# A change to a kernel

A Trainium2 kernel in raw Bass for eight cores. Each change is traced through the code before it is run; then its result is given, and at the end why.

## The reference

~~~python
import jax, jax.numpy as jnp
from jax import lax
import numpy as np
D_MODEL = 1024
BATCH = 8
SEQ = 4096
DEPTH = 2
N_EVEN = (DEPTH + 1) // 2
N_ODD = DEPTH // 2
EPS = 1e-6
A_WIDTH = D_MODEL // 2
CONV_WIDTH = 3
B_WIDTH = D_MODEL // 2
HG_HEADS = 4
HG_DK = B_WIDTH // HG_HEADS
HG_DV = B_WIDTH // HG_HEADS
HG_CHUNK = 64
IN0_SIZES = (A_WIDTH, A_WIDTH, A_WIDTH, B_WIDTH, B_WIDTH, B_WIDTH, B_WIDTH)
IN0_COLS = sum(IN0_SIZES)
IN0_SPLITS = tuple(int(s) for s in np.cumsum(IN0_SIZES)[:-1])
GM_WIDTH = D_MODEL
GM_GROUPS = 4
GM_CHUNK = 128
D_FF = 4 * D_MODEL
kernel_name = "hybrid_conv_hgrn2_gmlp_adaln"
def rmsnorm(x, g):
    xf = x.astype(jnp.float32)
    inv = lax.rsqrt(jnp.mean(xf * xf, axis=-1, keepdims=True) + EPS)
    return (xf * inv).astype(x.dtype) * g
def layernorm(x, g, b):
    xf = x.astype(jnp.float32)
    mu = jnp.mean(xf, axis=-1, keepdims=True)
    xc = xf - mu
    inv = lax.rsqrt(jnp.mean(xc * xc, axis=-1, keepdims=True) + EPS)
    return (xc * inv).astype(x.dtype) * g + b
def ada_modulation(c, w, b):
    m = jnp.einsum('bd,de->be', jax.nn.silu(c), w) + b
    return jnp.split(m[:, None, :], 6, axis=-1)
def short_conv_mixer(gate_b, gate_c, h, w_conv, b_conv):
    z = gate_c * h
    s = z.shape[1]
    zp = jnp.pad(z, ((0, 0), (CONV_WIDTH - 1, 0), (0, 0)))
    conv = b_conv
    for tap in range(CONV_WIDTH):
        conv = conv + zp[:, tap:tap + s, :] * w_conv[tap]
    return gate_b * conv
def hgrn2_mixer(q, f_logit, i, g, lower_bound, gain):
    f32 = jnp.float32
    bsz, s, _ = q.shape
    n_chunks = s // HG_CHUNK
    lb = lower_bound.astype(f32)
    f = lb + (1.0 - lb) * jax.nn.sigmoid(f_logit.astype(f32))
    log_f = jnp.log(f)
    k = 1.0 - f
    def to_chunks(t, d):
        return t.reshape(bsz, n_chunks, HG_CHUNK, HG_HEADS, d).transpose(1, 0, 3, 2, 4)
    qc = to_chunks(q.astype(f32), HG_DK)
    kc = to_chunks(k, HG_DK)
    lfc = to_chunks(log_f, HG_DK)
    vc = to_chunks(i.astype(f32), HG_DV)
    causal = jnp.tril(jnp.ones((HG_CHUNK, HG_CHUNK), dtype=bool))[:, :, None]
    def step(state, inp):
        qb, kb, lfb, vb = inp
        cum = jnp.cumsum(lfb, axis=2)
        o_inter = jnp.einsum('bhck,bhkv->bhcv', qb * jnp.exp(cum), state)
        diff = cum[:, :, :, None, :] - cum[:, :, None, :, :]
        decay = jnp.exp(jnp.where(causal, diff, -jnp.inf))
        scores = jnp.einsum('bhtk,bhtsk,bhsk->bhts', qb, decay, kb)
        o_intra = jnp.einsum('bhts,bhsv->bhtv', scores, vb)
        last = cum[:, :, -1:, :]
        k_dec = kb * jnp.exp(last - cum)
        new_state = (jnp.exp(last[:, :, 0, :])[..., None] * state
                     + jnp.einsum('bhck,bhcv->bhkv', k_dec, vb))
        return new_state, o_inter + o_intra
    s0 = jnp.zeros((bsz, HG_HEADS, HG_DK, HG_DV), f32)
    _, o = lax.scan(step, s0, (qc, kc, lfc, vc))
    o = o.transpose(1, 0, 3, 2, 4).reshape(bsz, s, HG_HEADS, HG_DV)
    o = o * lax.rsqrt(jnp.mean(o * o, axis=-1, keepdims=True) + EPS)
    o = o.reshape(bsz, s, HG_HEADS * HG_DV) * gain.astype(f32) * jax.nn.silu(g.astype(f32))
    return o.astype(q.dtype)
def spatial_gating_mixer(z, ln_g, ln_b, w_s, b_s):
    u, v = jnp.split(z, 2, axis=-1)
    v = layernorm(v, ln_g, ln_b)
    bsz, s, e = v.shape
    vc = v.reshape(bsz, s // GM_CHUNK, GM_CHUNK, GM_GROUPS, e // GM_GROUPS)
    mask = jnp.tril(jnp.ones((GM_CHUNK, GM_CHUNK), dtype=w_s.dtype))
    w = w_s * mask
    mixed = jnp.einsum('gts,bnsgd->bntgd', w, vc) + b_s.T[None, None, :, :, None]
    return u * mixed.reshape(bsz, s, e)
def setup_inputs(seed: int = 0) -> dict:
    key = jax.random.key(seed)
    ks = jax.random.split(key, 24)
    nrm = jax.random.normal
    D = D_MODEL
    inp = {}
    inp["x"] = nrm(ks[0], (BATCH, SEQ, D), jnp.float32)
    inp["c"] = nrm(ks[1], (BATCH, D), jnp.float32)
    inp["ada_w"] = nrm(ks[2], (DEPTH, D, 6 * D), jnp.float32) * D ** -0.5
    inp["ada_b"] = nrm(ks[3], (DEPTH, 6 * D), jnp.float32) * 0.02
    inp["norm_mix_g"] = 1.0 + 0.02 * nrm(ks[4], (DEPTH, D), jnp.float32)
    inp["norm_ffn_g"] = 1.0 + 0.02 * nrm(ks[5], (DEPTH, D), jnp.float32)
    inp["w_in0"] = nrm(ks[6], (N_EVEN, D, IN0_COLS), jnp.float32) * D ** -0.5
    inp["conv_w"] = nrm(ks[7], (N_EVEN, CONV_WIDTH, A_WIDTH), jnp.float32) * CONV_WIDTH ** -0.5
    inp["conv_b"] = 0.02 * nrm(ks[8], (N_EVEN, A_WIDTH), jnp.float32)
    inp["hg_lb"] = 0.5 * nrm(ks[9], (DEPTH + 1, B_WIDTH), jnp.float32)
    inp["hg_gain"] = 1.0 + 0.02 * nrm(ks[10], (N_EVEN, B_WIDTH), jnp.float32)
    inp["w_out0"] = nrm(ks[11], (N_EVEN, A_WIDTH + B_WIDTH, D), jnp.float32) * (A_WIDTH + B_WIDTH) ** -0.5
    inp["w_in1"] = nrm(ks[12], (N_ODD, D, 2 * GM_WIDTH), jnp.float32) * D ** -0.5
    inp["b_in1"] = 0.02 * nrm(ks[13], (N_ODD, 2 * GM_WIDTH), jnp.float32)
    inp["gm_ln_g"] = 1.0 + 0.02 * nrm(ks[14], (N_ODD, GM_WIDTH), jnp.float32)
    inp["gm_ln_b"] = 0.02 * nrm(ks[15], (N_ODD, GM_WIDTH), jnp.float32)
    inp["gm_ws"] = nrm(ks[16], (N_ODD, GM_GROUPS, GM_CHUNK, GM_CHUNK), jnp.float32) * GM_CHUNK ** -0.5
    inp["gm_bs"] = 1.0 + 0.02 * nrm(ks[17], (N_ODD, GM_GROUPS, GM_CHUNK), jnp.float32)
    inp["w_out1"] = nrm(ks[18], (N_ODD, GM_WIDTH, D), jnp.float32) * GM_WIDTH ** -0.5
    inp["w_ff1"] = nrm(ks[19], (DEPTH, D, D_FF), jnp.float32) * D ** -0.5
    inp["w_ff2"] = nrm(ks[20], (DEPTH, D_FF, D), jnp.float32) * D_FF ** -0.5
    inp["final_g"] = 1.0 + 0.02 * nrm(ks[21], (D,), jnp.float32)
    return inp
def reference(x, c, ada_w, ada_b, norm_mix_g, norm_ffn_g, w_in0, conv_w, conv_b,
              hg_lb, hg_gain, w_out0, w_in1, b_in1, gm_ln_g, gm_ln_b, gm_ws, gm_bs,
              w_out1, w_ff1, w_ff2, final_g):
    lower_bounds = jnp.cumsum(jax.nn.softmax(hg_lb.astype(jnp.float32), axis=0), axis=0)
    for layer in range(DEPTH):
        sh1, sc1, g1, sh2, sc2, g2 = ada_modulation(c, ada_w[layer], ada_b[layer])
        h = rmsnorm(x, norm_mix_g[layer]) * (1.0 + sc1) + sh1
        j = layer // 2
        if layer % 2 == 0:
            p = jnp.einsum('bsd,de->bse', h, w_in0[j])
            a_b, a_c, a_h, b_q, b_f, b_i, b_g = jnp.split(p, IN0_SPLITS, axis=-1)
            y_a = short_conv_mixer(a_b, a_c, a_h, conv_w[j], conv_b[j])
            y_b = hgrn2_mixer(b_q, b_f, b_i, b_g, lower_bounds[layer], hg_gain[j])
            y = jnp.einsum('bse,ed->bsd', jnp.concatenate([y_a, y_b], axis=-1), w_out0[j])
        else:
            z = jax.nn.gelu(jnp.einsum('bsd,de->bse', h, w_in1[j]) + b_in1[j])
            y = spatial_gating_mixer(z, gm_ln_g[j], gm_ln_b[j], gm_ws[j], gm_bs[j])
            y = jnp.einsum('bse,ed->bsd', y, w_out1[j])
        x = x + g1 * y
        h = rmsnorm(x, norm_ffn_g[layer]) * (1.0 + sc2) + sh2
        hid = jnp.square(jax.nn.relu(jnp.einsum('bsd,df->bsf', h, w_ff1[layer])))
        x = x + g2 * jnp.einsum('bsf,fd->bsd', hid, w_ff2[layer])
    return rmsnorm(x, final_g)
~~~

## The kernel

This version passes the check below. Parts that the changes do not touch are left out, as marked.

~~~python
import contextlib
import numpy as np
import concourse.bass as bass
import concourse.mybir as mybir
from concourse.bass_utils import run_bass_kernel_spmd
F32 = mybir.dt.float32
BF16 = mybir.dt.bfloat16
AF = mybir.ActivationFunctionType
ALU = mybir.AluOpType
D = 1024
S = 4096
TT = 512
NT = S // TT
# ... lines 14 to 17 left out
V_NMG = 104
V_NFG = 120
V_CONVW = 136
# ... lines 21 to 23 left out
V_BIN1U = 168
V_FING = 176
V_LNG = 184
V_LNB = 192
NVEC = 256
R_BV = 0
R_LNB = 1024
R_BS = 2048
R_FG = 2560
NROW = 3584
C_ID = 0
C_MBD = 128
C_TRIL = 256
# ... lines 37 to 40 left out
T_GELU = "gelu_apprx_tanh_and_others"
# ... lines 42 to 44 left out
    def __init__(self, name, lo=-1, hi=-1):
# ... lines 46 to 48 left out
        self.lo = lo
# ... lines 50 to 57 left out
        self.last = None
class Op:
    __slots__ = ("i", "q", "fn", "cost", "dsem", "table", "nbytes", "preds", "succs", "npred", "key", "end", "tok",
                 "known", "ready")
class Prog:
# ... lines 63 to 69 left out
        self.key_shift = 0
    def dsem(self):
        d = DSem(self.stack.enter_context(self.nc.semaphore("d%d" % len(self.dsems))), len(self.dsems))
        self.dsems.append(d)
        return d
    def buf(self, name, lo, size):
        b = Buf(name, lo, lo + size)
        for o in self.ranged:
            if o.lo < b.hi and b.lo < o.hi:
                b.over.append(o)
                o.over.append(b)
        self.ranged.append(b)
        return b
    def op(self, q, fn, reads=(), writes=(), cost=0.1, dsem=None, table=None, nbytes=0, after=()):
        o = Op()
        o.i = len(self.ops)
# ... lines 86 to 91 stand in the diff
                if x.w is not None:
                    preds.add(x.w)
        for b in writes:
            if b.w is not None:
                preds.add(b.w)
            preds.update(b.r)
            for x in b.over:
                if x.w is not None:
                    preds.add(x.w)
                preds.update(x.r)
        if dsem is not None:
            if dsem.last is not None:
                preds.add(dsem.last)
            dsem.last = o.i
# ... lines 106 to 128 left out
    def schedule(self):
# ... lines 130 to 136 left out
        table = None
# ... lines 138 to 141 left out
        while left:
# ... lines 143 to 173 left out
            if o.dsem is not None:
# ... lines 175 to 198 left out
    def place_waits(self, glob, order):
# ... lines 200 to 204 left out
        for n, o in enumerate(glob):
# ... lines 206 to 208 left out
            for p in sorted(o.preds, key=lambda p: -pos[p]):
                po = ops[p]
                if po.q == "pe" and o.q == "pe" and po.dsem is None:
# ... lines 212 to 222 left out
            if o.dsem is None:
                count[o.q] += 1
                o.tok = (("q", o.q), count[o.q])
            else:
                o.dsem.count += 16
                o.tok = (("d", o.dsem.i), o.dsem.count)
            o.known = dict(k)
        self.q = {}
        for q in ENGINES:
            lst = []
            for kind, x in order[q]:
# ... lines 234 to 241 left out
                if x.dsem is None:
                    lst.append(("o", x.fn, self.sem[q], 1))
                else:
                    lst.append(("o", x.fn, x.dsem.h, 16))
            self.q[q] = lst
        for q in ENGINES:
            if count[q]:
                self.q["sp"].append(("w", self.sem[q], count[q]))
# ... lines 250 to 262 left out
SLOT = 8192
AR = 51680 * 4
KB = 1024
def build_program(ntiles=NT):
    nc = bass.Bass("TRN2", target_bir_lowering=False)
    dt = nc.dram_tensor
    x_d = dt("x", [8, 128, S], F32, kind="ExternalInput").ap()
    vecs_d = dt("vecs", [NVEC, 128], F32, kind="ExternalInput").ap()
    rows_d = dt("rows", [1, NROW], F32, kind="ExternalInput").ap()
# ... lines 272 to 279 left out
    gmws_d = dt("gm_ws", [4, 128, 128], F32, kind="ExternalInput").ap()
    out_d = dt("out", [8, 128, S], F32, kind="ExternalOutput").ap()
    xs_d = dt("xs", [8, 128, S], F32, kind="Internal").ap()
    with contextlib.ExitStack() as stack:
        P = Prog(nc, stack)
        sb = lambda name, shape, dtype: stack.enter_context(nc.sbuf_tensor("sb_" + name, shape, dtype))
# ... lines 286 to 288 left out
        onesD = sb("onesD", [128, 128], BF16)
# ... lines 290 to 297 left out
        ps = stack.enter_context(nc.psum_tensor("ps", [128, 8, 512], F32))
        psT = ps[:, 7, :].bitcast(BF16)
        bank = [Buf("bank%d" % i) for i in range(8)]
        ident = consts[:, C_ID:C_ID + 128]
        maskbd = consts[:, C_MBD:C_MBD + 128]
        tril = consts[:, C_TRIL:C_TRIL + 128]
        cmask = consts[:, C_CMASK:C_CMASK + 512]
        b_consts, b_vcol, b_small, b_sil, b_lb = Buf("consts"), Buf("vcol"), Buf("small"), Buf("sil"), Buf("lb")
        b_mod = [[Buf("mod%d_%d" % (l, g)) for g in range(6)] for l in range(2)]
        b_s1 = [[Buf("s1_%d_%d" % (l, w)) for w in range(2)] for l in range(2)]
        xsb = [[Buf("xs%d_%d" % (t, c)) for c in range(8)] for t in range(NT)]
# ... lines 309 to 323 left out
        class Region:
            def __init__(self, start, end=AR):
                self.o = int(start)
                self.end = int(end)
            def take(self, name, shape, dtype, nbuf=1):
                v, sz = view(self.o, shape, dtype)
                sz = (sz + 31) // 32 * 32
                per = sz // nbuf
                bufs = [P.buf("%s%d" % (name, i), self.o + i * per, per) for i in range(nbuf)]
                self.o += sz
                assert self.o <= self.end, (name, self.o, self.end)
                return v, bufs
        def mm(e, out, lhsT, rhs, start, stop, skip=False):
            return e.matmul(out, lhsT, rhs, start=start, stop=stop, skip_group_check=skip)
        def act(out, in_, func, reads, writes, cost=0.6, table=None, bias=None, scale=1.0):
            if bias is None:
                f = lambda e: e.activation(out=out, in_=in_, func=func, scale=scale)
            else:
                f = lambda e: e.activation(out=out, in_=in_, func=func, bias=bias, scale=scale)
            return P.op("act", f, reads, writes, cost, table=table)
        def tt(out, in0, in1, op, reads, writes, cost=0.68, q="dve"):
            return P.op(q, lambda e: e.tensor_tensor(out=out, in0=in0, in1=in1, op=op), reads, writes, cost)
        def stt(out, in0, scalar, in1, op0, op1, reads, writes, cost=0.75):
            return P.op("dve", lambda e: e.scalar_tensor_tensor(out=out, in0=in0, scalar=scalar, in1=in1, op0=op0,
                                                                op1=op1), reads, writes, cost)
        def ts(out, in0, s1, s2, op0, op1, reads, writes, cost=0.44):
            if s2 is None:
                f = lambda e: e.tensor_scalar(out=out, in0=in0, scalar1=s1, scalar2=None, op0=op0)
            else:
                f = lambda e: e.tensor_scalar(out=out, in0=in0, scalar1=s1, scalar2=s2, op0=op0, op1=op1)
            return P.op("dve", f, reads, writes, cost)
        def dma(q, out, in_, reads, writes, ds, nbytes, after=()):
            return P.op(q, lambda e: e.dma_start(out=out, in_=in_), reads, writes, 0.4, dsem=ds, nbytes=nbytes,
                        after=after)
        def memset(ap, val, writes, q="dve"):
            return P.op(q, lambda e: e.memset(ap, val), (), writes, 0.1)
        nmain = [0]
        mains = [[0, 1, 2]]
# ... lines 362 to 368 stand in the diff
                for k, (a, b) in enumerate(pairs):
                    ins = mm(e, ps[:, bk, :], a, b, start and k == 0, stop and k == n - 1)
                return ins
            return P.op("pe", f, reads, [bank[bk]], cost)
        def mod(l, grp, c):
            return modc[:, l * 48 + grp * 8 + c:l * 48 + grp * 8 + c + 1]
        def scol(l, which, c):
            o = l * 16 + which * 8 + c
            return s1c[:, o:o + 1]
        def vc(base, i):
            return vcol[:, base + i:base + i + 1]
        wslot = [P.buf("wslot%d" % k, k * SLOT, SLOT) for k in range(16)]
        wds = [P.dsem() for _ in range(16)]
# ... lines 382 to 386 left out
        def slot_view(k, kind):
            v, _ = view(k * SLOT, [128, SLOT // 2], BF16)
            return v.rearrange("p (a b) -> p a b", b=(512 if kind == "k" else D))
        def load_w(k, kind, src):
            pool_dma(slot_view(k, kind), src, [], [wslot[k]], wds[k], 2 << 20)
        w0v = win0_d.rearrange("(kc p) e -> p kc e", p=128)
        wo0v = wout0_d.rearrange("(kc p) e -> p kc e", p=128)
        w1v = win1_d.rearrange("(kc p) e -> p kc e", p=128)
        wo1v = wout1_d.rearrange("(kc p) e -> p kc e", p=128)
        d_c, d_v = P.dsem(), P.dsem()
# ... lines 397 to 421 left out
        def ada_piece(l, pc, ap, b, ds):
# ... lines 423 to 425 left out
            def f(e):
                ins = None
                for es in range(2):
                    for kc in range(8):
                        ins = mm(e, ps[:, bk, es:es + 1], ap[:, kc, es * 128:(es + 1) * 128], siluc[:, kc:kc + 1],
                                 kc == 0, kc == 7)
                return ins
# ... lines 433 to 437 left out
            if pc % 4 == 3 and grp in (1, 4):
                w = 0 if grp == 1 else 1
                base = (V_NMG if w == 0 else V_NFG) + l * 8
                o = l * 16 + w * 8
                stt(s1c[:, o:o + 8], modc[:, l * 48 + grp * 8:l * 48 + grp * 8 + 8], 1.0, vcol[:, base:base + 8],
                    ALU.add, ALU.mult, [b_mod[l][grp], b_vcol], [b_s1[l][w]], 0.15)
        RM = Region(72 * KB, 144 * KB)
        hT1, hTb1 = RM.take("hT1", [128, 8, TT], BF16, 8)
        vt1, vtb1 = RM.take("vt1", [128, 4, 512], BF16, 4)
        ycA1, ycAb1 = RM.take("ycA1", [128, 4, TT], BF16, 4)
        Sr, Srb = RM.take("Sr", [128, 14, 128], F32, 14)
# ... lines 449 to 454 stand in the diff
        Kb = [P.buf("K%d" % i, k0 + i * 3136, 3136) for i in range(2)]
        RM.o += 6336
        Q, Qb = RM.take("Q", [128, 4, TT], BF16, 4)
        scT, scTb = RM.take("scT", [128, 2, 512], BF16, 2)
        kdT, kdTb = RM.take("kdT", [128, 2, 512], BF16, 2)
        invo, (invob,) = RM.take("invo", [128, TT], F32)
        t1, (t1b,) = RM.take("t1", [128, TT], F32)
        RM = Region(144 * KB, 160 * KB)
        hT0, hTb0 = RM.take("hT0", [128, 8, TT], BF16, 8)
        vt0, vtb0 = RM.take("vt0", [128, 4, 512], BF16, 4)
        ycA0, ycAb0 = RM.take("ycA0", [128, 4, TT], BF16, 4)
        RM = Region(160 * KB, 176 * KB)
        xr, xrb = RM.take("xr", [128, 8, TT], F32, 8)
        RM = Region(176 * KB)
# ... lines 469 to 471 left out
        RM = Region(186.25 * KB)
        invB, (b_inv,) = RM.take("invB", [128, TT], F32)
        tmp, tmpb = RM.take("tmp", [128, 2, TT], F32, 2)
        ad1, (ad1b,) = RM.take("ad1", [128, 8, 256], BF16)
        ycB, ycBb = RM.take("ycB", [128, 4, TT], BF16, 4)
        osq, (osqb,) = RM.take("osq", [128, TT], BF16)
        hal, halb = RM.take("hal", [128, 4, 8], F32, 4)
        el, elb = RM.take("el", [128, 2, 8], F32, 2)
        hTs, hTbs = [hT0, hT1], [hTb0, hTb1]
        vts, vtbs = [vt0, vt1], [vtb0, vtb1]
        ycAs, ycAbs = [ycA0, ycA1], [ycAb0, ycAb1]
# ... lines 483 to 509 stand in the diff
                 invB, b_inv, tmp, tmpb)
        WV, WF, WQ, WG, WC, WH, WB, WO0, WO1 = range(9)
        win = {k: slot_view(k, "k") for k in range(9)}
        def m0_proj(t, slot, j):
            p = t % 2
            bk = next_main()
            w = win[slot]
            group8(bk, lambda k: w[:, k, j * 128:(j + 1) * 128], lambda k: hTs[p][:, k, :],
                   [wslot[slot]] + hTbs[p])
            return bk
        def m0_v(t, g):
            p = t % 2
            bk = next_main()
            w = win[WV]
            group8(bk, lambda k: hTs[p][:, k, g * 128:(g + 1) * 128], lambda k: w[:, k, :],
                   [wslot[WV]] + hTbs[p])
            act(vts[p][:, g, :], ps[:, bk, :], AF.Copy, [bank[bk]], [vtbs[p][g]])
        def m0_f(t, j):
            s = (j % 2) * 5
            bk = m0_proj(t, WF, j)
            act(G[:, s, :], ps[:, bk, :], AF.Tanh, [bank[bk]], [Gb[s]], table=T_SILU, scale=0.5)
        def m0_g(t, j):
            bk = m0_proj(t, WG, j)
            act(sg[:, j, :], ps[:, bk, :], AF.Silu, [bank[bk]], [sgb[j]], table=T_SILU)
        def c8(ap, t=64):
            return ap.rearrange("p (c t) -> p c t", t=t)
        def m0_gates(t, j):
# ... lines 537 to 565 left out
        def m0_unit(t, j):
# ... lines 567 to 619 left out
            for part in range(2):
                def fX(e, part=part):
                    ins = None
                    for c in range(part * 4, part * 4 + 4):
                        ins = mm(e, ps[:, BO, c * 64:(c + 1) * 64].rearrange("p (a t) -> p a t", t=32),
# ... lines 625 to 633 left out
        def m0_conv(t, j):
# ... lines 635 to 641 left out
            act(acc[:, r, :], zz[:, r, 2:TT + 2], AF.Identity, [zzb[r], b_vcol], [accb[r]], 0.75, bias=vc(V_CONVB, j),
                scale=vc(V_CONVW, 8 + j))
            act(hal[:, j, 0:2], zz[:, r, TT:TT + 2], AF.Copy, [zzb[r]], [halb[j]], 0.22)
            for tap in (1, 0):
                stt(acc[:, r, :], zz[:, r, tap:tap + TT], vc(V_CONVW, tap * 4 + j), acc[:, r, :], ALU.mult, ALU.add,
                    [zzb[r], accb[r], b_vcol], [accb[r]])
            bk = m0_proj(t, WB, j)
            tt(ycAs[p][:, j, :], ps[:, bk, :], acc[:, r, :], ALU.mult, [bank[bk], accb[r]], [ycAbs[p][j]])
# ... lines 650 to 656 stand in the diff
                       lambda k: ycAs[p][:, k, :] if k < 4 else ycB[:, k - 4, :],
                       [wslot[WO0 + c // 4]] + ycAbs[p] + ycBb)
                stt(xr[:, s, :], ps[:, bk, :], mod(0, 2, c), xr[:, s, :], ALU.mult, ALU.add,
# ... lines 660 to 711 stand in the diff
            R = Region(160 * KB)
            xa1, xab1 = R.take("fx1%d" % l, [128, 8, TT], F32, 8)
            xas, xabs = [xa0, xa1], [xab0, xab1]
            h, hb = R.take("fh%d" % l, [128, 8, TT], BF16, 8)
            rt, rtb = R.take("frt%d" % l, [128, 2, TT], BF16, 2)
            R = Region(186.25 * KB)
            inv, (invb_,) = R.take("finv%d" % l, [128, TT], F32)
            if final:
                tm, tmb = R.take("ftm%d" % l, [128, 1, TT], F32, 1)
                fiv, (fivb,) = R.take("ffiv%d" % l, [128, TT], F32)
                fsq, fsqb = R.take("fsq%d" % l, [128, 8, TT], BF16, 8)
            else:
# ... lines 724 to 730 stand in the diff
                xa, xab = xas[t % 2], xabs[t % 2]
                for q in range(4):
                    dma("sp", xa[:, 2 * q:2 * q + 2, :],
                        xs_d[2 * q:2 * q + 2, :, t * TT:(t + 1) * TT].rearrange("c p t -> p c t"),
                        xsb[t][2 * q:2 * q + 2], xab[2 * q:2 * q + 2], lsem[t % 2][q], 1 << 19)
            def norm_f(t):
                xa, xab = xas[t % 2], xabs[t % 2]
                for c in range(8):
# ... lines 739 to 743 left out
                for c in range(8):
                    tb = c % len(tmb)
                    tt(tm[:, tb, :], xa[:, c, :], inv, ALU.mult, [xab[c], invb_], [tmb[tb]])
                    act(h[:, c, :], tm[:, tb, :], AF.Identity, [tmb[tb], b_mod[l][3], b_s1[l][1]], [hb[c]], 0.75,
                        bias=mod(l, 3, c), scale=scol(l, 1, c))
            def ff1(t, half):
                for fl in range(16):
                    fc = half * 16 + fl
                    bk = next_main()
                    w = w1[fc // 4]
                    group8(bk, lambda k: w[:, k, (fc % 4) * 128:(fc % 4) * 128 + 128], lambda k: h[:, k, :],
                           [wslot[m1s[fc // 4]]] + hb)
                    r = fl % 2
                    act(rt[:, r, :], ps[:, bk, :], AF.Relu, [bank[bk]], [rtb[r]])
                    tt(hid[:, fl, :], rt[:, r, :], rt[:, r, :], ALU.mult, [rtb[r]], [hidb[fl]], 0.43)
            def ff2(t, half):
                xa, xab = xas[t % 2], xabs[t % 2]
                for c in range(8):
                    bk = next_main()
                    for part in range(2):
                        def lhs(k, part=part):
# ... lines 765 to 773 left out
            def store(t, dst, bufs):
                xa, xab = xas[t % 2], xabs[t % 2]
                for q in range(4):
                    dma("sp", dst[2 * q:2 * q + 2, :, t * TT:(t + 1) * TT].rearrange("c p t -> p c t"),
                        xa[:, 2 * q:2 * q + 2, :], xab[2 * q:2 * q + 2], bufs[2 * q:2 * q + 2],
                        ssem[t % 2][q], 1 << 19)
            def final_norm(t):
                xa, xab = xas[t % 2], xabs[t % 2]
                bk = next_main()
                group8(bk, lambda k: onesD[:], lambda k: fsq[:, k, :], [b_small] + fsqb)
                act(fiv, ps[:, bk, :], AF.Ln, [bank[bk], b_small], [fivb], 0.7, T_EXP, epsc[:, 0:1])
                act(fiv, fiv, AF.Exp, [fivb], [fivb], 0.6, T_EXP, scale=-0.5)
                for c in range(8):
# ... lines 787 to 832 stand in the diff
            onb, (onbb,) = R.take("onb", [128, 128], BF16)
            st6, st6b = R.take("st6", [128, 4, 16], F32, 4)
            mv, (mvb,) = R.take("mv", [128, 4, 2], F32)
            rs, (rsb,) = R.take("rs", [128, 4], F32)
            nb, (nbb,) = R.take("nb", [128, 4], F32)
            R = Region(186.25 * KB)
            invB, (b_inv,) = R.take("m1inv", [128, TT], F32)
# ... lines 840 to 923 stand in the diff
                           [wslot[4 + c // 4]] + ymb)
# ... lines 925 to 942 stand in the diff
            def _(e):
                P.emit("pe", e)
            @block.scalar
            def _(e):
                P.emit("act", e)
            @block.vector
            def _(e):
                P.emit("dve", e)
            @block.gpsimd
            def _(e):
                P.emit("pool", e)
            @block.sync
            def _(e):
# ... lines 956 to 1011 left out
~~~

## The check

Each version is built for the chip and then run in the instruction-level simulator with its race detector on. The run must end, and the outputs must be finite and agree with the reference within bounds. A version can fail by a data race, a semaphore race, a deadlock, NaN or inf, wrong values, a read of memory that it has not written, or a refusal by the build. The simulator fills memory that was never written with NaN and refuses most reads of bytes that still belong to an earlier tile. The race detector takes semaphore waits and drains, with what follows from them, as order. Queue order serves between TensorE's matmuls and transposes, except in the row-tile case below; on another engine it does not order a compute instruction's write after an earlier compute instruction's read, whatever the distance. It also counts as data races, when nothing orders them, two engines on one PSUM bank and 32-partition quadrant, reads included; two matmuls from different row tiles of one tiling mode into one bank and quadrant; and two Pool instructions in which different Q7 cores both read or both write the same 16 partitions, the cores being counted from each operand's start partition. A wait on an engine's compute instruction covers its earlier compute instructions. Most reads of SBUF or PSUM bytes last written under another tensor's name are refused, padding included.

## Change 1, to the kernel above

~~~diff
--- before.py
+++ after.py
@@ -86,6 +86,7 @@
         o.q, o.fn, o.cost, o.dsem, o.table, o.nbytes = q, fn, cost, dsem, table, nbytes
         preds = set(a.i for a in after if a is not None)
         for b in reads:
+            assert b.w is not None or b.lo < 0, b.name
             if b.w is not None:
                 preds.add(b.w)
             for x in b.over:
@@ -362,7 +363,7 @@
         def next_main():
             nmain[0] += 1
             return mains[0][nmain[0] % len(mains[0])]
-        def group8(bk, lhs, rhs, reads, n=8, start=True, stop=True, cost=1.8):
+        def group8(bk, lhs, rhs, reads, n=8, start=True, stop=True, cost=1.73):
             pairs = [(lhs(k), rhs(k)) for k in range(n)]
             def f(e):
                 ins = None
@@ -449,6 +450,7 @@
         Sc, Scb = RM.take("Sc", [128, 4, 128], F32, 4)
         Sb, Sbb = RM.take("Sb", [128, 16, 128], BF16, 16)
         sg, sgb = RM.take("sg", [128, 4, TT], BF16, 4)
+        G0 = RM.o
         G, Gb = RM.take("G", [128, 10, TT], F32, 10)
         k0 = RM.o
         Kf, _ = view(k0, [128, 3168], BF16)
@@ -483,27 +485,36 @@
         ad1s = P.dsem()
         xls = [P.dsem() for _ in range(8)]
         xss = [P.dsem() for _ in range(8)]
-        nx = [0]
-        def x_load(xr, xrb, src, sbufs, c, t):
-            s = nx[0] % len(xrb)
-            nx[0] += 1
+        nx = {}
+        def x_load(ring, src, sbufs, c, t):
+            xr, xrb, base = ring
+            n = nx.get(base, 0)
+            nx[base] = n + 1
+            s = base + n % 4
             dma("sp", xr[:, s, :], src[c, :, t * TT:(t + 1) * TT], sbufs, [xrb[s]], xls[s], 1 << 18)
             return s
-        def norm(l, which, t, src, sb_of, xr, xrb, h, hb, invB, b_inv, tmp, tmpb):
+        def norm_a(t, src, sb_of, xr, xrb, sq, sqb, bk=None):
             for c in range(8):
-                s = x_load(xr, xrb, src, sb_of(t, c), c, t)
-                act(h[:, c, :], xr[:, s, :], AF.Square, [xrb[s]], [hb[c]])
-            bk = next_main()
-            group8(bk, lambda k: onesD[:], lambda k: h[:, k, :], [b_small] + hb)
+                s = x_load((xr, xrb, 0), src, sb_of(t, c), c, t)
+                act(sq[:, c, :], xr[:, s, :], AF.Square, [xrb[s]], [sqb[c]])
+            if bk is None:
+                bk = next_main()
+            group8(bk, lambda k: onesD[:], lambda k: sq[:, k, :], [b_small] + sqb)
+            return bk
+        def norm_inv(bk, invB, b_inv):
             act(invB, ps[:, bk, :], AF.Ln, [bank[bk], b_small], [b_inv], 0.7, T_EXP, epsc[:, 0:1])
             act(invB, invB, AF.Exp, [b_inv], [b_inv], 0.6, T_EXP, scale=-0.5)
+        def norm_b(l, which, t, src, sb_of, xr, xrb, h, hb, invB, b_inv, tmp, tmpb):
             sh = 0 if which == 0 else 3
             for c in range(8):
-                s = x_load(xr, xrb, src, sb_of(t, c), c, t)
+                s = x_load((xr, xrb, 0), src, sb_of(t, c), c, t)
                 tb = c % 2
                 tt(tmp[:, tb, :], xr[:, s, :], invB, ALU.mult, [xrb[s], b_inv], [tmpb[tb]])
                 act(h[:, c, :], tmp[:, tb, :], AF.Identity, [tmpb[tb], b_mod[l][sh], b_s1[l][which]], [hb[c]], 0.75,
                     bias=mod(l, sh, c), scale=scol(l, which, c))
+        def norm(l, which, t, src, sb_of, xr, xrb, h, hb, invB, b_inv, tmp, tmpb):
+            norm_inv(norm_a(t, src, sb_of, xr, xrb, h, hb), invB, b_inv)
+            norm_b(l, which, t, src, sb_of, xr, xrb, h, hb, invB, b_inv, tmp, tmpb)
         def m0_norm(t):
             p = t % 2
             norm(0, 0, t, x_d, lambda t, c: [], xr, xrb, hTs[p], hTbs[p],
@@ -650,7 +661,7 @@
         def m0_out(t):
             p = t % 2
             for c in range(8):
-                s = x_load(xr, xrb, x_d, [], c, t)
+                s = x_load((xr, xrb, 4), x_d, [], c, t)
                 bk = next_main()
                 w = win[WO0 + c // 4]
                 group8(bk, lambda k: w[:, k, (c % 4) * 128:(c % 4) * 128 + 128],
@@ -660,52 +671,58 @@
                     [bank[bk], xrb[s], b_mod[0][2]], [xrb[s]])
                 dma("sp", xs_d[c, :, t * TT:(t + 1) * TT], xr[:, s, :], [xrb[s]], [xsb[t][c]], xss[s], 1 << 18)
         for n in range(8):
-            v, _ = view(5 * SLOT + n * 4096, [128, 8, 256], BF16)
-            b = P.buf("ada0_%d" % n, 5 * SLOT + n * 4096, 4096)
+            v, _ = view(n * 4096, [128, 8, 256], BF16)
+            b = P.buf("ada0_%d" % n, n * 4096, 4096)
             ada_piece(0, n, v, b, P.dsem())
-        for k, ch in ((WF, 4), (WG, 6), (WV, 5), (WQ, 3), (WC, 1), (WH, 2), (WB, 0)):
+        xst = []
+        for t in range(2):
+            xv, xvb = Region(G0 if t == 0 else 7 * SLOT).take("x0_%d" % t, [128, 8, TT], F32, 8)
+            xst.append((xv, xvb))
+            for q in range(4):
+                dma("sp", xv[:, 2 * q:2 * q + 2, :], x_d[2 * q:2 * q + 2, :, t * TT:(t + 1) * TT].rearrange("c p t -> p c t"),
+                    [], xvb[2 * q:2 * q + 2], xls[t * 4 + q], 1 << 19)
+        for k, ch in ((WV, 5), (WC, 1), (WH, 2), (WB, 0), (WF, 4), (WG, 6), (WQ, 3)):
             load_w(k, "k", w0v[:, :, ch * 512:(ch + 1) * 512])
         memset(hal[:], 0.0, halb)
         memset(Sc[:], 0.0, Scb)
         memset(Kf, 0.0, Kb)
-        m0_norm(0)
+        for t in range(2):
+            xv, xvb = xst[t]
+            h, hb = hTs[t], hTbs[t]
+            for c in range(8):
+                act(h[:, c, :], xv[:, c, :], AF.Square, [xvb[c]], [hb[c]])
+            bk = next_main()
+            group8(bk, lambda k: onesD[:], lambda k: h[:, k, :], [b_small] + hb)
+            norm_inv(bk, invB, b_inv)
+            for c in range(8):
+                tt(xv[:, c, :], xv[:, c, :], invB, ALU.mult, [xvb[c], b_inv], [xvb[c]])
+                act(h[:, c, :], xv[:, c, :], AF.Identity, [xvb[c], b_mod[0][0], b_s1[0][0]], [hb[c]], 0.75,
+                    bias=mod(0, 0, c), scale=scol(0, 0, c))
         m0_ada = [8, 9, 10, 11] + list(range(12, 24))
+        for t in range(2):
+            for g in range(4):
+                m0_v(t, g)
+        for t in range(2):
+            for j in range(4):
+                m0_conv(t, j)
+        for n in m0_ada[:4]:
+            ada_piece(0, n, ad1, ad1b, ad1s)
         for k in range(2):
             load_w(WO0 + k, "k", wo0v[:, :, k * 512:(k + 1) * 512])
-        for n in m0_ada[:4]:
-            ada_piece(0, n, ad1, ad1b, ad1s)
-        for t in range(NT):
-            for pr in range(2):
-                j0, j1 = 2 * pr, 2 * pr + 1
-                m0_f(t, j0)
-                m0_f(t, j1)
-                m0_g(t, j0)
-                m0_g(t, j1)
-                m0_gates(t, j0)
-                m0_gates(t, j1)
-                if pr == 0:
-                    for g in range(4):
-                        m0_v(t, g)
-                m0_unit(t, j0)
-                m0_conv(t, j0)
-                if pr == 0 and t + 1 < NT:
-                    m0_norm(t + 1)
-                m0_unit(t, j1)
-                m0_conv(t, j1)
-                if t < 6:
-                    for n in m0_ada[4 + 2 * t + pr:5 + 2 * t + pr]:
-                        ada_piece(0, n, ad1, ad1b, ad1s)
-            m0_out(t)
+        def m0_pair(t, j):
+            for i in (j, j + 1):
+                m0_f(t, i)
+            for i in (j, j + 1):
+                m0_g(t, i)
+        def m0_step_ada(t, k):
+            if t < 6:
+                for n in m0_ada[4 + 2 * t + k:5 + 2 * t + k]:
+                    ada_piece(0, n, ad1, ad1b, ad1s)
         def ffn(l, final, m1s, m2s):
             w1 = [slot_view(k, "k") for k in m1s]
             w2 = [slot_view(k, "w") for k in m2s]
             v1 = wff1_d[l].rearrange("(kc p) e -> p kc e", p=128)
             v2 = wff2_d[l].rearrange("(fc p) d -> p fc d", p=128)
-            for half in range(2):
-                for i in range(half * 4, half * 4 + 4):
-                    load_w(m1s[i], "k", v1[:, :, i * 512:(i + 1) * 512])
-                for i in range(half * 4, half * 4 + 4):
-                    load_w(m2s[i], "w", v2[:, i * 4:(i + 1) * 4, :])
             ho, xo = (144, 128) if final else (128, 144)
             hid, hidb = Region(ho * KB).take("hid%d" % l, [128, 16, TT], BF16, 16)
             xa0, xab0 = Region(xo * KB).take("fx0%d" % l, [128, 8, TT], F32, 8)
@@ -724,7 +741,6 @@
                 tm, tmb = R.take("ftm%d" % l, [128, 2, TT], F32, 2)
                 adr = [R.take("fad%d_%d" % (l, i), [128, 8, 256], BF16) for i in range(2)]
                 ads = [P.dsem(), P.dsem()]
-            mains[0] = [0, 1, 2, 3, 4, 5, 6, 7]
             lsem = [[P.dsem() for _ in range(4)] for _ in range(2)]
             ssem = [[P.dsem() for _ in range(4)] for _ in range(2)]
             def load(t):
@@ -787,46 +803,56 @@
                     stt(xa[:, c, :], xa[:, c, :], vc(V_FING, c), fiv, ALU.mult, ALU.mult,
                         [xab[c], fivb, b_vcol], [xab[c]])
                 store(t, out_d, [Buf("o") for _ in range(8)])
-            load(0)
-            norm_f(0)
-            for t in range(NT):
-                if not final and 1 <= t <= 6:
-                    for n in range(4 * (t - 1), 4 * t):
-                        ada_piece(1, n, adr[n % 2][0], adr[n % 2][1][0], ads[n % 2])
-                if t + 1 < NT:
-                    load(t + 1)
-                ff1(t, 0)
-                ff2(t, 0)
-                ff1(t, 1)
-                if t + 1 < NT:
-                    norm_f(t + 1)
-                ff2(t, 1)
-                if final:
-                    final_norm(t)
-                else:
-                    store(t, xs_d, xsb[t])
-        ffn(0, False, [WV, WF, WG, WQ, WO0, WO1, 10, 11], [WC, WH, WB, 9, 12, 13, 14, 15])
+            def pre():
+                P.key_shift = -300
+                load(0)
+                norm_f(0)
+                P.key_shift = 0
+            def run(hook):
+                for half in range(2):
+                    for i in range(half * 4, half * 4 + 4):
+                        load_w(m1s[i], "k", v1[:, :, i * 512:(i + 1) * 512])
+                    for i in range(half * 4, half * 4 + 4):
+                        load_w(m2s[i], "w", v2[:, i * 4:(i + 1) * 4, :])
+                mains[0] = [0, 1, 2, 3, 4, 5, 6, 7]
+                for t in range(NT):
+                    if not final and 1 <= t <= 6:
+                        for n in range(4 * (t - 1), 4 * t):
+                            ada_piece(1, n, adr[n % 2][0], adr[n % 2][1][0], ads[n % 2])
+                    if t + 1 < NT:
+                        load(t + 1)
+                    ff1(t, 0)
+                    ff2(t, 0)
+                    ff1(t, 1)
+                    if t + 1 < NT:
+                        norm_f(t + 1)
+                    if t == NT - 1 and hook is not None:
+                        hook()
+                    ff2(t, 1)
+                    if final:
+                        final_norm(t)
+                    else:
+                        store(t, xs_d, xsb[t])
+            return pre, run
         def m1():
             l = 1
-            for i in (2, 3, 0, 1):
-                load_w((i + 2) % 4, "k", w1v[:, :, i * 512:(i + 1) * 512])
-            for i in range(2):
-                load_w(4 + i, "k", wo1v[:, :, i * 512:(i + 1) * 512])
             wi = [slot_view((k + 2) % 4, "k") for k in range(4)]
             wo = [slot_view(4 + k, "k") for k in range(2)]
-            mains[0] = [0, 1, 2, 3, 4, 5]
-            R = Region(96 * KB, 128 * KB)
+            R = Region(80 * KB, 88 * KB)
+            RB, RBb = R.take("RB", [128, 8, 128], F32, 8)
+            bsB, (bsb,) = R.take("bsB", [128, 512], F32)
+            ws, (wsb,) = R.take("ws", [128, 4, 128], F32)
+            R = Region(88 * KB, 128 * KB)
+            sq, sqb = R.take("m1sq", [128, 8, TT], BF16, 8)
             vn, vnb = R.take("vn", [128, 4, D], BF16, 4)
             uT, ub = R.take("u", [128, 8, TT], BF16, 8)
             ym, ymb = R.take("ym", [128, 8, TT], BF16, 8)
-            RB, RBb = R.take("RB", [128, 8, 128], F32, 8)
             R = Region(128 * KB)
             gv, gvb = R.take("gv", [128, 8, 512], F32, 8)
             xr, xrb = R.take("m1x", [128, 8, TT], F32, 8)
             h1, hb1 = R.take("m1h1", [128, 8, TT], BF16, 8)
             t1, t1b = R.take("m1t", [128, 2, TT], F32, 2)
-            bsB, (bsb,) = R.take("bsB", [128, 512], F32)
-            ws, (wsb,) = R.take("ws", [128, 4, 128], F32)
+            R = Region(176 * KB)
             h0, hb0 = R.take("m1h0", [128, 8, TT], BF16, 8)
             hs, hbs = [h0, h1], [hb0, hb1]
             wmT, (wmb,) = R.take("wmT", [128, 4, 128], BF16)
@@ -840,84 +866,64 @@
             tmp, tmpb = R.take("m1tmp", [128, 2, TT], F32, 2)
             bvB, (bvb,) = R.take("bvB", [128, D], F32)
             gp, gpb = R.take("gp", [128, 2, 512], F32, 2)
-            d1, d2, d3 = P.dsem(), P.dsem(), P.dsem()
-            dma("sp", bvB, rows_d[0:1, R_BV:R_BV + D].partition_broadcast(128), [], [bvb], d1, 1 << 19)
-            dma("sp", bsB, rows_d[0:1, R_BS:R_BS + 512].partition_broadcast(128), [], [bsb], d2, 1 << 18)
-            dma("sp", ws, gmws_d.rearrange("g t s -> t g s"), [], [wsb], d3, 1 << 18)
-            tt(ws, ws, tril.unsqueeze(1).to_broadcast([128, 4, 128]), ALU.mult, [wsb, b_consts], [wsb])
-            memset(onb, 1.0, [onbb])
-            bk0 = next_main()
-            def f(e):
-                ins = None
-                for g in range(4):
-                    ins = e.transpose(out=ps[:, bk0, g * 128:(g + 1) * 128], in_=ws[:, g, :], identity=ident)
-                return ins
-            P.op("pe", f, [wsb, b_consts], [bank[bk0]], 0.8)
-            act(wmT, ps[:, bk0, :].rearrange("p (g t) -> p g t", t=128), AF.Copy, [bank[bk0]], [wmb])
-            bk1 = next_main()
-            P.op("pe", lambda e: mm(e, ps[:, bk1, :], onb, wmT.rearrange("p g t -> p (g t)"), True, True),
-                 [onbb, wmb], [bank[bk1]], 0.25)
-            for ec in range(8):
-                g = ec // 2
-                stt(RB[:, ec, :], ps[:, bk1, g * 128:(g + 1) * 128], vc(V_LNB, ec), bsB[:, g * 128:(g + 1) * 128],
-                    ALU.mult, ALU.add, [bank[bk1], b_vcol, bsb], [RBb[ec]], 0.35)
-            def n1(t):
+            xb = lambda t, c: [xsb[t][c]]
+            nbk = {}
+            def n1a(t):
+                nbk[t] = norm_a(t, xs_d, xb, xr, xrb, sq, sqb, 5)
+            def n1i(t):
+                norm_inv(nbk[t], invB, b_inv)
+            def n1b(t):
+                norm_b(1, 0, t, xs_d, xb, xr, xrb, hs[t % 2], hbs[t % 2], invB, b_inv, tmp, tmpb)
+            def v_mm(t, k):
                 h, hb = hs[t % 2], hbs[t % 2]
-                norm(1, 0, t, xs_d, lambda t, c: [xsb[t][c]], xr, xrb, h, hb, invB, b_inv,
-                     tmp, tmpb)
-            def v_part(t):
-                h, hb = hs[t % 2], hbs[t % 2]
-                for g in range(4):
-                    for hh in range(2):
-                        bk = next_main()
-                        w = wi[2 + hh]
-                        group8(bk, lambda k: h[:, k, g * 128:(g + 1) * 128], lambda k: w[:, k, :],
-                               [wslot[hh]] + hb)
-                        tt(gp[:, hh, :], ps[:, bk, :], bvB[:, hh * 512:(hh + 1) * 512], ALU.add, [bank[bk], bvb], [gpb[hh]])
-                        i = g * 2 + hh
-                        act(gv[:, i, :], gp[:, hh, :], AF.Gelu_apprx_tanh, [gpb[hh]], [gvb[i]], table=T_GELU)
-                        P.op("dve", lambda e, g=g, hh=hh, i=i: e.bn_stats(out=st6[:, g, hh * 6:hh * 6 + 6], in_=gv[:, i, :]),
-                             [gvb[i]], [st6b[g]], 0.69)
-                    P.op("dve", lambda e, g=g: e.bn_aggr(out=mv[:, g, :], in_=st6[:, g, 0:12]), [st6b[g]], [mvb], 0.21)
+                g, hh = k // 2, k % 2
+                bk = next_main()
+                w = wi[2 + hh]
+                group8(bk, lambda k: h[:, k, g * 128:(g + 1) * 128], lambda k: w[:, k, :], [wslot[hh]] + hb)
+                tt(gp[:, hh, :], ps[:, bk, :], bvB[:, hh * 512:(hh + 1) * 512], ALU.add, [bank[bk], bvb], [gpb[hh]])
+                act(gv[:, k, :], gp[:, hh, :], AF.Gelu_apprx_tanh, [gpb[hh]], [gvb[k]], table=T_GELU)
+                P.op("dve", lambda e: e.bn_stats(out=st6[:, g, hh * 6:hh * 6 + 6], in_=gv[:, k, :]),
+                     [gvb[k]], [st6b[g]], 0.69)
+                if hh:
+                    P.op("dve", lambda e: e.bn_aggr(out=mv[:, g, :], in_=st6[:, g, 0:12]), [st6b[g]], [mvb], 0.21)
+            def v_rs():
                 act(rs, mv[:, :, 1], AF.Ln, [mvb, b_small], [rsb], 0.25, T_EXP, epsc[:, 0:1])
                 act(rs, rs, AF.Exp, [rsb], [rsb], 0.25, T_EXP, scale=-0.5)
                 stt(nb, mv[:, :, 0], -1.0, rs, ALU.mult, ALU.mult, [mvb, rsb], [nbb], 0.1)
+            def v_ln():
                 for g in range(4):
+                    gg = gv[:, 2 * g:2 * g + 2, :].rearrange("p a b -> p (a b)")
+                    rd = [gvb[2 * g], gvb[2 * g + 1], rsb, nbb]
                     if g % 2 == 0:
-                        act(vn[:, g, :], gv[:, 2 * g:2 * g + 2, :].rearrange("p a b -> p (a b)"), AF.Identity,
-                            [gvb[2 * g], gvb[2 * g + 1], rsb, nbb], [vnb[g]], 1.3, bias=nb[:, g:g + 1],
-                            scale=rs[:, g:g + 1])
+                        act(vn[:, g, :], gg, AF.Identity, rd, [vnb[g]], 1.3, bias=nb[:, g:g + 1], scale=rs[:, g:g + 1])
                     else:
-                        ts(vn[:, g, :], gv[:, 2 * g:2 * g + 2, :].rearrange("p a b -> p (a b)"), rs[:, g:g + 1],
-                           nb[:, g:g + 1], ALU.mult, ALU.add, [gvb[2 * g], gvb[2 * g + 1], rsb, nbb], [vnb[g]], 0.8)
-            def u_part(t):
+                        ts(vn[:, g, :], gg, rs[:, g:g + 1], nb[:, g:g + 1], ALU.mult, ALU.add, rd, [vnb[g]], 0.8)
+            def u_mm(t, ec):
                 h, hb = hs[t % 2], hbs[t % 2]
-                for ec in range(8):
-                    bk = next_main()
-                    w = wi[ec // 4]
-                    group8(bk, lambda k: w[:, k, (ec % 4) * 128:(ec % 4) * 128 + 128], lambda k: h[:, k, :],
-                           [wslot[2 + ec // 4]] + hb)
-                    act(uT[:, ec, :], ps[:, bk, :], AF.Gelu_apprx_tanh, [bank[bk], b_vcol], [ub[ec]], 0.65, T_GELU,
-                        vc(V_BIN1U, ec))
-            def c_part(t):
-                for ec in range(8):
-                    bk = 6 + ec % 2
-                    def f(e, ec=ec, bk=bk):
-                        ins = None
-                        for g in range(4):
-                            ins = mm(e, ps[:, bk, g * 128:(g + 1) * 128], vn[:, g, ec * 128:(ec + 1) * 128],
-                                     wmT[:, ec // 2, :], True, True)
-                        return ins
-                    P.op("pe", f, vnb + [wmb], [bank[bk]], 0.4)
-                    r = ec % 2
-                    stt(t1[:, r, :].rearrange("p (g t) -> p g t", t=128),
-                        ps[:, bk, :].rearrange("p (g t) -> p g t", t=128), vc(V_LNG, ec),
-                        RB[:, ec, :].unsqueeze(1).to_broadcast([128, 4, 128]), ALU.mult, ALU.add,
-                        [bank[bk], b_vcol, RBb[ec]], [t1b[r]])
-                    tt(ym[:, ec, :], t1[:, r, :], uT[:, ec, :], ALU.mult, [t1b[r], ub[ec]], [ymb[ec]])
+                bk = next_main()
+                w = wi[ec // 4]
+                group8(bk, lambda k: w[:, k, (ec % 4) * 128:(ec % 4) * 128 + 128], lambda k: h[:, k, :],
+                       [wslot[2 + ec // 4]] + hb)
+                act(uT[:, ec, :], ps[:, bk, :], AF.Gelu_apprx_tanh, [bank[bk], b_vcol], [ub[ec]], 0.69, T_GELU,
+                    vc(V_BIN1U, ec))
+            def c_mm(ec):
+                bk = 6 + ec % 2
+                def f(e):
+                    ins = None
+                    for g in range(4):
+                        ins = mm(e, ps[:, bk, g * 128:(g + 1) * 128], vn[:, g, ec * 128:(ec + 1) * 128],
+                                 wmT[:, ec // 2, :], True, True)
+                    return ins
+                P.op("pe", f, vnb + [wmb], [bank[bk]], 0.4)
+                r = ec % 2
+                stt(t1[:, r, :].rearrange("p (g t) -> p g t", t=128),
+                    ps[:, bk, :].rearrange("p (g t) -> p g t", t=128), vc(V_LNG, ec),
+                    RB[:, ec, :].unsqueeze(1).to_broadcast([128, 4, 128]), ALU.mult, ALU.add,
+                    [bank[bk], b_vcol, RBb[ec]], [t1b[r]])
+                tt(ym[:, ec, :], t1[:, r, :], uT[:, ec, :], ALU.mult, [t1b[r], ub[ec]], [ymb[ec]])
             def o_part(t):
                 for c in range(8):
-                    s = x_load(xr, xrb, xs_d, [xsb[t][c]], c, t)
+                    s = x_load((xr, xrb, 4), xs_d, [xsb[t][c]], c, t)
                     bk = next_main()
                     w = wo[c // 4]
                     group8(bk, lambda k: w[:, k, (c % 4) * 128:(c % 4) * 128 + 128], lambda k: ym[:, k, :],
@@ -925,18 +931,110 @@
                     stt(xr[:, s, :], ps[:, bk, :], mod(l, 2, c), xr[:, s, :], ALU.mult, ALU.add,
                         [bank[bk], xrb[s], b_mod[l][2]], [xrb[s]])
                     dma("sp", xs_d[c, :, t * TT:(t + 1) * TT], xr[:, s, :], [xrb[s]], [xsb[t][c]], xss[s], 1 << 18)
-            n1(0)
-            v_part(0)
-            for t in range(NT):
-                u_part(t)
-                if t + 1 < NT:
-                    n1(t + 1)
-                c_part(t)
-                if t + 1 < NT:
-                    v_part(t + 1)
-                o_part(t)
-        m1()
-        ffn(1, True, [6, 7, 8, 9, 2, 3, 12, 13], [10, 11, 0, 1, 4, 5, 14, 15])
+            def pre():
+                P.key_shift = -300
+                d1, d2, d3 = P.dsem(), P.dsem(), P.dsem()
+                dma("sp", bvB, rows_d[0:1, R_BV:R_BV + D].partition_broadcast(128), [], [bvb], d1, 1 << 19)
+                dma("sp", bsB, rows_d[0:1, R_BS:R_BS + 512].partition_broadcast(128), [], [bsb], d2, 1 << 18)
+                dma("sp", ws, gmws_d.rearrange("g t s -> t g s"), [], [wsb], d3, 1 << 18)
+                tt(ws, ws, tril.unsqueeze(1).to_broadcast([128, 4, 128]), ALU.mult, [wsb, b_consts], [wsb])
+                memset(onb, 1.0, [onbb])
+                bk0 = next_main()
+                def f(e):
+                    ins = None
+                    for g in range(4):
+                        ins = e.transpose(out=ps[:, bk0, g * 128:(g + 1) * 128], in_=ws[:, g, :], identity=ident)
+                    return ins
+                P.op("pe", f, [wsb, b_consts], [bank[bk0]], 0.8)
+                act(wmT, ps[:, bk0, :].rearrange("p (g t) -> p g t", t=128), AF.Copy, [bank[bk0]], [wmb])
+                bk1 = next_main()
+                P.op("pe", lambda e: mm(e, ps[:, bk1, :], onb, wmT.rearrange("p g t -> p (g t)"), True, True),
+                     [onbb, wmb], [bank[bk1]], 0.25)
+                for ec in range(8):
+                    g = ec // 2
+                    stt(RB[:, ec, :], ps[:, bk1, g * 128:(g + 1) * 128], vc(V_LNB, ec), bsB[:, g * 128:(g + 1) * 128],
+                        ALU.mult, ALU.add, [bank[bk1], b_vcol, bsb], [RBb[ec]], 0.35)
+                n1a(0)
+                n1i(0)
+                n1b(0)
+                P.key_shift = 0
+            def run():
+                for i in (2, 3, 0, 1):
+                    load_w((i + 2) % 4, "k", w1v[:, :, i * 512:(i + 1) * 512])
+                for i in range(2):
+                    load_w(4 + i, "k", wo1v[:, :, i * 512:(i + 1) * 512])
+                mains[0] = [0, 1, 2, 3, 4]
+                for k in range(8):
+                    v_mm(0, k)
+                n1a(1)
+                v_rs()
+                n1i(1)
+                v_ln()
+                n1b(1)
+                for t in range(NT):
+                    for k in range(8):
+                        u_mm(t, k)
+                        c_mm(k)
+                        if t + 1 < NT:
+                            v_mm(t + 1, k)
+                        if k == 2 and t + 2 < NT:
+                            n1a(t + 2)
+                    if t + 1 < NT:
+                        v_rs()
+                        if t + 2 < NT:
+                            n1i(t + 2)
+                        v_ln()
+                    if t + 2 < NT:
+                        n1b(t + 2)
+                    if t == NT - 1:
+                        f1[0]()
+                    o_part(t)
+            return pre, run
+        f1 = ffn(1, True, [6, 7, 8, 9, 2, 3, 11, 12], [0, 1, 10, 13, 4, 5, 14, 15])
+        m0_pair(0, 0)
+        m0_gates(0, 0)
+        for t in range(NT):
+            last = t == NT - 1
+            m0_gates(t, 1)
+            m0_unit(t, 0)
+            if t >= 2:
+                m0_conv(t, 0)
+            if 2 <= t + 1 < NT:
+                m0_norm(t + 1)
+            m0_pair(t, 2)
+            m0_gates(t, 2)
+            if last:
+                m0_conv(t, 1)
+            m0_unit(t, 1)
+            if last:
+                m0_conv(t, 2)
+            elif t >= 2:
+                m0_conv(t, 1)
+            m0_step_ada(t, 0)
+            m0_gates(t, 3)
+            if last:
+                m0_conv(t, 3)
+            m0_unit(t, 2)
+            if t >= 2 and not last:
+                m0_conv(t, 2)
+            if t + 1 < NT:
+                m0_pair(t + 1, 0)
+                m0_gates(t + 1, 0)
+            m0_unit(t, 3)
+            if t >= 2 and not last:
+                m0_conv(t, 3)
+            m0_step_ada(t, 1)
+            if 2 <= t + 1 < NT:
+                for g in range(4):
+                    m0_v(t + 1, g)
+            if last:
+                f0_pre, f0_run = ffn(0, False, [WV, WF, WG, WQ, WO0, WO1, 10, 11], [WC, WH, WB, 9, 12, 13, 14, 15])
+                f0_pre()
+            m0_out(t)
+        m1_pre, m1_run = m1()
+        f0_run(m1_pre)
+        m1_run()
+        f1[1](None)
         P.schedule()
         with nc.Block() as block:
             @block.tensor
~~~

### Trace

1. The hunks in order.
- `op`: an assert that every read ranged buffer has a recorded writer.
- `group8`: the cost default becomes 1.73, a scheduler estimate.
- `G0 = RM.o`: names the start of `G`.
- Norm: `x_load` takes a ring base; `norm` splits into `norm_a`, `norm_inv`, `norm_b`.
- `m0_out`: ring base 4.
- M0 start: ada pieces move to bytes 0..32 KB; x tiles 0 and 1 are staged at `G0` and `7 * SLOT`; both norms, all `m0_v` and `m0_conv` of tiles 0 and 1 come first; weights are reordered.
- `ffn`: becomes `pre`/`run` with a hook; `mains` and the weight loads move into `run`.
- `m1`: new regions (80 KB, 88 KB, 176 KB), per-k helpers, norm sums in bank 5, mains 0..4.
- Tail: a new m0 loop, early `f0_pre`, `m1_pre` as hook, `f1[0]()` before the last `o_part`.

2. Does `x_load` lose a semaphore or slot? `s = base + n % 4`, so norms use slots 0..3 and outputs 4..7, with `xls[s]`. Staging uses `xls[t * 4 + q]`, 0..7, once each. A later load on the same semaphore takes `dsem.last` as a predecessor, so increments on one semaphore stay chained. Slot reuse is ordered by `[xrb[s]]`. Closed.

3. Staging space. The ada pieces end at 32 KB, in slots 0..3 (WV, WF, WQ, WG). `x0_1` covers 56..72 KB, slots 7 and 8 (WO0, WO1), loaded only after the two norms. `x0_0` takes 16 KB of `G`'s 20 KB, so `Kf` at `k0` is untouched by it. `P.buf` adds each overlap on both sides, so the first `m0_f` into `Gb[0]` and the `load_w` of slot 7 wait for the readers. Closed.

4. The early norms read `b_mod[0][0]` and `b_s1[0][0]`. Pieces 0..7 are traced first, and piece 7 writes `s1c` (grp 1, `pc % 4 == 3`). `xv` is scaled in place by DVE and then read by ACT, tracked on `xvb[c]`. `h` serves as square scratch and then output, ordered by `hb` through the matmul. Closed.

5. Conv order. `hal` carries the two last columns from tile t to t+1. Tiles 0 and 1 run `for t` outside `for j`; tiles 2..6 run j = 0,1,2,3 within their trip. Trip 7 runs conv 0, then conv 1 before unit 1, conv 2 after it, and conv 3 before unit 2: each once. `ycAs[0]` gets tile 2 in trip 2, after `m0_out(0)`. Closed.

6. `hTs` and `vts`. Trip 1 runs `m0_norm(2)` into `hT0`; tile 0's projections are all traced by then. Trip 4 writes tile 5 into `hT1` after all of tile 3. `m0_v(t + 1, g)` comes after `m0_unit(t, 3)` and writes the parity that tile t-1 had. Trip 7 starts no norm. Closed.

7. Does the interleave clobber gate scratch? `m0_f` writes `G[:, s, :]` with `s = (j % 2) * 5`. In trip 0, `m0_pair(t, 2)` writes slots 0 and 5 (j = 2, 3) after `m0_gates(t, 1)` and before `m0_unit(t, 1)`. Likewise `m0_pair(t + 1, 0)` writes slot 5 before `m0_unit(t, 3)`. If a unit read slot `s` of its own gates, tile values would be replaced, finite and wrong, because the tracker orders by trace order. The bodies of `m0_gates` and `m0_unit` are left out. The printed part shows only that `m0_f` puts the tanh, an input of the gates, in slot s. Slots 6..9 of j = 1 are not written by `m0_pair`, and `m0_gates(t, 2)` has parity 0. `K` and `el` hold two buffers each; each parity is rewritten only after its unit (gates 2 after unit 0, gates 3 after unit 1). `Q` and `sg` hold four: `m0_pair(t + 1, 0)` writes `sg` 0 and 1, whose units have run. This stays open for slot 5 alone.

8. M0 ada: `m0_ada[4 + 2 * t + k:...]` for t < 6, k = 0, 1 gives indices 4..15, each once. Pieces 8..11 precede the loop, so `mod(0, 2, c)` is written before `m0_out(0)`. Closed.

9. `f0_pre` in trip 7. `xa0` is at 144..160 KB over `hT0`, `vt0`, `ycA0`, last used by tile 6; tile 7 has parity 1. `h` is at 176..184 KB, where conv scratch may lie; conv 3 of tile 7 is already traced. `inv` and `tm` share bytes with `invB` and `tmp`, idle since `m0_norm(7)`. `adr[1]` (196.25..200.25 KB) covers `ycB` but is written only in `run`, after `m0_out(7)`. `xa1` over `xr` is also first loaded in `run`. `load(0)` reads `xsb[0]`, stored by `m0_out(0)`. Closed.

10. `m1_pre` runs in FFN 0's trip 7, after `ff1(7, 1)` and before `ff2(7, 1)`. `RB`, `bsB`, `ws` total 4 + 2 + 2 = 8 KB, exactly 80..88 KB: slot 10, an ff1 weight now finished. `sq` is slot 11, also ff1. `wmT` at 184 KB covers `rt`, last read in `ff1(7, 1)`. `h0` covers FFN `h`, also finished there. The x ring slots 0..3 lie at 144..152 KB over `xa0`, whose last tile is 6; tile 7 lives in `xa1`. `bvB` covers `adr[0]`, whose pieces ended in trip 6. `vn`, `gv` and `h1` are written first in `m1_run`, after `ff2(7, 1)` and `store(7)`. Closed.

11. The m1 pipeline. Bank 5 serves only norm sums: mains are 0..4 and `c_mm` uses 6 and 7. In trip 0, `n1a(2)` comes at k = 2, `n1i(2)` after `v_rs`, and `n1b(2)` writes `h0` after all of `u_mm(0)`. `invB` for tile 1 was consumed by `n1b(1)` earlier. In trip 3, `v_mm(4, k)` reads `h0`, written by `n1b(4)` at the end of trip 2. `v_ln` rewrites `vn` after all eight `c_mm`. Trip 6 skips `n1a(8)`; trip 7 skips `v_mm`. The deferred functions in `v_mm` and `c_mm` use the arguments and locals of their own call, so no loop variable changes under them. Closed.

12. `f1[0]()` in trip 7: `xa0` of FFN 1 is at 128..144 KB over `gv`, last read by `v_ln` in trip 6. Its `h` covers `h0`, last used for tile 6. `fsq` ends at 192.25 + 8 = 200.25 KB, under 201.875 KB. FFN 1's weight slots 10 to 14 overlap `RB`, `sq`, `vn`, `uT`, `ym`; the overlap lists order those loads. `rt` over `wmT` is written only in `run`. Closed.

13. Does the new assert fire? Printed reads have earlier writers: `halb`, `Scb` and `Kb` by memset, weights by `load_w` before each projection, `adr` by its pieces. Banks and `xsb` have `lo` -1 and are exempt. WQ is loaded before the loop, WO0 and WO1 before `m0_out`. Reads inside the units are left out.

14. `key_shift = -300` alters a priority whose use is left out; predecessors still stand in `op`, all of lower index, so the dependency graph has no cycle. The PE-to-PE wait omission is old, and one PE queue completes matmuls in program order, as the Trainium skill's TensorE page states.

15. Weighing. No printed line gives a race, a cycle or an overrun. The riskiest new access is the `m0_f` write to `G` slot 5 ahead of the odd unit; nothing printed shows a unit reading that slot, and the other double buffers are kept by parity with care. The riskiest printed overlay, m1's setup in slots 10 and 11, closes on the hook's place after `ff1(t, 1)`. The forecast is a pass, with wrong values through slot 5 as the main remaining risk.

Verdict before the run: it passes the check (chance of passing: 77 in 100).

### Result

The version passed the check. It also gave the right result on a Trainium2 chip.

## Why change 1 passed

A near version produced NaN or inf:

~~~text
NonfiniteError: dt.float32@ps_set+2560:[[4096, 128], [1, 512]]_acted has 32041 nan elements, 48.89068603515625%
~~~

From that version to this one:

~~~diff
--- before.py
+++ after.py
@@ -494,9 +494,10 @@
             dma("sp", xr[:, s, :], src[c, :, t * TT:(t + 1) * TT], sbufs, [xrb[s]], xls[s], 1 << 18)
             return s
-        def norm_a(t, src, sb_of, xr, xrb, sq, sqb):
+        def norm_a(t, src, sb_of, xr, xrb, sq, sqb, bk=None):
             for c in range(8):
                 s = x_load((xr, xrb, 0), src, sb_of(t, c), c, t)
                 act(sq[:, c, :], xr[:, s, :], AF.Square, [xrb[s]], [sqb[c]])
-            bk = next_main()
+            if bk is None:
+                bk = next_main()
             group8(bk, lambda k: onesD[:], lambda k: sq[:, k, :], [b_small] + sqb)
             return bk
@@ -869,5 +870,5 @@
             nbk = {}
             def n1a(t):
-                nbk[t] = norm_a(t, xs_d, xb, xr, xrb, sq, sqb)
+                nbk[t] = norm_a(t, xs_d, xb, xr, xrb, sq, sqb, 5)
             def n1i(t):
                 norm_inv(nbk[t], invB, b_inv)
@@ -963,5 +964,5 @@
                 for i in range(2):
                     load_w(4 + i, "k", wo1v[:, :, i * 512:(i + 1) * 512])
-                mains[0] = [0, 1, 2, 3, 4, 5]
+                mains[0] = [0, 1, 2, 3, 4]
                 for k in range(8):
                     v_mm(0, k)
~~~

The most fragile new value is the norm sum of a tile two ahead. `n1a(t + 2)` is issued at `k == 2`, but `n1i(t + 2)` reads its bank only after the k loop. Between them k = 3 to 7 each run `u_mm` and `v_mm`, ten `next_main()` calls.

Three lines keep the sum: `norm_a(t, xs_d, xb, xr, xrb, sq, sqb, 5)`, `mains[0] = [0, 1, 2, 3, 4]` and `bk = 6 + ec % 2`. During `run` no other group gets bank 5, and the next `n1a` comes after that `n1i`.

The near version took the sum's bank from a rotation of six. The sixth later call, `v_mm` at k = 5, returned the same bank and overwrote the sum with signed projections. By the code, `op` makes predecessors from recorded accesses, so this is ordered and no race: `Ln` simply reads the later contents. The message fits: offset 2560 is 5 * 512, likely bank 5 of `ps`, and 32041 of 65536 values are NaN, about half, as a logarithm of signed numbers gives. It does not name the instruction.

The trace in hindsight. The forecast was right. Step 11 decided it: "Bank 5 serves only norm sums: mains are 0..4 and `c_mm` uses 6 and 7", true inside `run`. It did not count the ten allocations between sum and read, and step 15 ranked `G` slot 5 and the setup overlays above this place. Step 7 rested on the left-out bodies of `m0_gates` and `m0_unit`, step 9 partly on unseen conv scratch, and step 13 on reads inside the units. The pass, with the right result on the chip, settles these: slot 5 gave no wrong value and the assert did not fire.

To carry over. When software pipelining moves the read of a PSUM sum away from its matmul, count the bank-rotation calls issued in between: if they reach the rotation's length, the sum needs a bank outside the rotation or an earlier read.
